# A change to a kernel

A Trainium2 kernel in raw Bass. Each change is traced through the code before it is run; then its result is given, and at the end why.

## The inputs

From the reference program:

~~~python
D_MODEL = 1024
BATCH = 1
SEQ = 512
DEPTH = 2
DEC_BATCH = 1
DEC_SEQ = 32
PAST_LEN = 512
CHUNK = 64
N_MIXERS = 2
N_GLA = (DEPTH + 1) // 2
N_DIFF = DEPTH // 2
GLA_HEADS = 4
GLA_DK = D_MODEL // 2 // GLA_HEADS
GLA_DV = D_MODEL // GLA_HEADS
GLA_RANK = 16
GLA_TAU = 16.0
GLA_IN = 2 * GLA_HEADS * GLA_DK + 2 * GLA_HEADS * GLA_DV + GLA_RANK
DIFF_HEADS = D_MODEL // 128
DIFF_HD = 64
DIFF_DV = 2 * DIFF_HD
DIFF_IN = DIFF_HEADS * (4 * DIFF_HD + DIFF_DV)
Q_BLOCK = 128
D_FF = 2816
CONV_W = 3
EPS = 1e-6
kernel_name = 'hybrid_gla_diffattn_convffn_stream_step'
~~~

The reference program's inputs, by name, type and shape:

~~~text
x_prompt: float32 [1, 512, 1024]
x_sample: float32 [1, 32, 1024]
state_gla: float32 [1, 1, 4, 128, 256]
cache_diff_k: float32 [1, 1, 512, 8, 2, 64]
cache_diff_v: float32 [1, 1, 512, 8, 128]
state_ffn_conv: float32 [2, 1, 2, 5632]
c_prompt: float32 [1, 1024]
c_sample: float32 [1, 1024]
norm_mix: float32 [2, 1024]
norm_ffn: float32 [2, 1024]
w_ada: float32 [2, 1024, 6144]
b_ada: float32 [2, 6144]
gla_w_in: float32 [1, 1024, 3088]
gla_w_alpha: float32 [1, 16, 512]
gla_b_alpha: float32 [1, 512]
gla_norm: float32 [1, 256]
gla_w_out: float32 [1, 1024, 1024]
diff_w_in: float32 [1, 1024, 3072]
diff_q_norm: float32 [1, 64]
diff_k_norm: float32 [1, 64]
diff_lambda: float32 [1, 4, 64]
diff_norm: float32 [1, 128]
diff_w_out: float32 [1, 1024, 1024]
ffn_w_in: float32 [2, 1024, 5632]
ffn_conv_w: float32 [2, 3, 5632]
ffn_conv_b: float32 [2, 5632]
ffn_w_out: float32 [2, 2816, 1024]
~~~

## The kernel

This version passes the check below. Parts that the changes do not touch are left out, as marked.

~~~python
import math
from contextlib import ExitStack
import concourse.bass as bass
from concourse import mybir
F32 = mybir.dt.float32
F32R = mybir.dt.float32r
BF16 = mybir.dt.bfloat16
U32 = mybir.dt.uint32
ALU = mybir.AluOpType
ACT = mybir.ActivationFunctionType
AX_X = mybir.AxisListType.X
P = 128
# ... lines 13 to 15 left out
BC = 256
D = 1024
KT = D // P
TP, TS = 512, 32
T = TP + TS
HALF = T // 2
# ... lines 22 to 25 left out
GH, DK, DV = 4, 128, 256
# ... lines 27 to 30 left out
FF = 2816
FT = FF // P
# ... lines 33 to 36 left out
NPAIR = DH // 2
SCALE = HD ** -0.5
LAM_INIT = 0.8 - 0.6 * math.exp(-0.3)
W = T + 2
CH = [6, 6, 6, 4]
C0 = [0, 6, 12, 18]
CMAX = 6
# ... lines 44 to 47 left out
GLA_RIDERS, FFN_RIDERS, LAST_RIDERS = list(range(8, 20)), list(range(20, 44)), list(range(44, 48))
ROW_RIDERS = GLA_RIDERS + FFN_RIDERS + LAST_RIDERS
GLA_ROWS_DONE = 4 * len(GLA_RIDERS)
FIRST_GATES_DONE, FFN_ROWS_DONE, ROWS_DONE = GLA_ROWS_DONE + 16, GLA_ROWS_DONE + 4 * len(FFN_RIDERS), 4 * len(ROW_RIDERS)
# ... lines 52 to 57 left out
for _name, _k in [("c", 2 * KT), ("norm_g", 4 * KT), ("b_ada", DEPTH * 6 * KT), ("gla_g", 2), ("d_gain", 1), ("q_gain", 1), ("k_gain", 1),
                  ("conv", 6 * DEPTH * 2 * FT)]:
# ... lines 60 to 63 left out
CST = {}
_n = 0
for _name, _k in [("ident", P), ("sel", 2), ("cmask", P), ("bones", P), ("selm", 2 * TS), ("fold", TS), ("smask", TS), ("isc0", 1), ("isc1", 1)]:
# ... lines 67 to 72 left out
    for kind, c in FFN_ORDER:
# ... lines 74 to 81 left out
BL = stream_blocks()
BN = {name: n for n, name in enumerate(BL)}
NB = len(BL)
# ... lines 85 to 89 left out
KA = 2 * (NPAIR - 1)
KMAJOR = [("qk", 0), ("gout", 0)]
QUAD = [("down", 0, 3, b) for b in range(4)]
# ... lines 93 to 98 stand in the diff
UNITS = []
for _b, _name in enumerate(BL):
    if _name[0] in ROW_KINDS:
        UNITS += [(_b, r, None) for r in range(NR)]
    elif _name[0] == "doutB":
        UNITS += [(_b, m, half) for half in range(2) for m in range(KT)]
    elif _name == QUAD[0]:
# ... lines 106 to 117 stand in the diff
    last, counts, small, turn = {}, {True: 0, False: 0}, 0, 0
    for u, (n, t, half) in enumerate(UNITS):
        kind = BL[n][0]
        if BL[n] in PAIRED:
# ... lines 122 to 125 left out
        elif BL[n] in KMAJOR:
            b = u - FIRST_U[n]
        elif kind in ("qk", "v", "r"):
            b = GLA_BANKS[turn % 3]
            turn += 1
        elif kind in ("dq", "dk", "dv", "doutA"):
            b = small % 2
# ... lines 133 to 138 stand in the diff
        prev.append(last.get(b))
        last[b] = u
    evac_no = [0] * len(UNITS)
    for n, name in enumerate(BL):
        if name[0] == "up" and name in PAIRED:
            us = BU[n] if name not in PAIR_OF else [BU[n][i] for i in (0, 2, 1, 3)]
        elif name in PAIR_OF:
# ... lines 146 to 159 stand in the diff
SHARED = (BN[QUAD[1]], BN[QUAD[3]])
ON_THIRD = {BN[("up", 0, 0, 0)]: BN[("v", GH - 1)], BN[("dk", 0)]: BN[("up", 0, 0, 0)], BN[("doutB", 0)]: BN[("dv", NPAIR - 1)]}
def place_weights():
    hi, hi_prev, low, low_prev = [], [], [], []
# ... lines 164 to 184 left out
HI_AT, HI_PREV, LOW_AT, LOW_PREV = place_weights()
def loaded_at(n):
    if n in SHARED:
        return 3 + SHARED.index(n), 16
    return LOW_AT[n][0], 16 * sum(LOW_AT[i][0] == LOW_AT[n][0] for i in range(n + 1) if i not in SHARED)
# ... lines 190 to 203 left out
block_units = lambda name: BU[BN[name]]
# ... lines 205 to 222 left out
UNIT_ORDER = [(0, 0), (0, 1), (0, 2), (0, 3), (None, NPR), (1, 3), (1, 2), (1, 1), (1, 0)]
# ... lines 224 to 229 stand in the diff
DOUT_B = list(range(FIRST_U[BN[("doutB", 0)]], LAST_U[BN[("doutB", 0)]] + 1))
TAIL_A = 4
def diff_fill(p):
    us = block_units(("dv", p))[2:]
    if p + 1 < NPAIR:
        us = us + block_units(("dk", p + 1)) + block_units(("dq", p + 1)) + block_units(("dv", p + 1))[:2]
        steps = DIFF_STEPS
    else:
        us = us + DOUT_A[:-TAIL_A]
# ... lines 239 to 241 left out
class Steps:
    def __init__(self, eng, sem):
        self.eng, self.sem, self.n = eng, sem, 0
    def then(self, ins):
        self.n += 1
        ins.then_inc(self.sem, 1)
        self.eng.wait_ge(self.sem, self.n)
def hybrid_stream_step(nc, A, O):
    ctx = ExitStack()
    with ctx:
        def sb(name, shape, dt=F32, c=ctx):
            return c.enter_context(nc.sbuf_tensor(name, shape, dt))
        def sem(name):
            return ctx.enter_context(nc.semaphore(name))
        ps = ctx.enter_context(nc.psum_tensor("ps", [P, 8, 512], F32))
        xT = sb("xT", [P, KT, T])
        h_hi = sb("h_hi", [P, KT, T], F32R)
        h_lo = sb("h_lo", [P, KT, T], F32R)
        raw = ExitStack()
        w_raw = sb("w_raw", [P, 3, KT * BC], c=raw)
# ... lines 262 to 278 stand in the diff
        w_third = sb("w_third", [P, KT * BC], F32R)
        pro = ExitStack()
# ... lines 281 to 314 left out
        act_hi = sb("act_hi", [P, 2, CMAX, W], F32R, c=f)
        act_lo = sb("act_lo", [P, 2, CMAX, W], F32R, c=f)
        new_conv = sb("new_conv", [P, 2 * FT, 4], c=f)
# ... lines 318 to 325 stand in the diff
        od_lo = sb("od_lo", [P, KA, T], F32R, c=d)
# ... lines 327 to 357 left out
        def hi_cols(n, c0, c1):
            slot, at = HI_AT[n]
            return w_third[:, at + c0:at + c1] if slot == 2 else w_hi[:, slot, at + c0:at + c1]
        def low_cols(t, n, c0, c1):
            slot, at = LOW_AT[n]
            return t[:, slot, at + c0:at + c1]
# ... lines 364 to 369 stand in the diff
        def product_at(i):
            b, c, _, _ = RIDER_AT[i]
            return b, slice(c, c + BC)
# ... lines 373 to 376 left out
        vec_in, cst_in, conv_in, masks_in = sem("vec_in"), sem("cst_in"), sem("conv_in"), sem("masks_in")
# ... lines 378 to 380 left out
        w_in = [sem("w_in%d" % i) for i in range(5)]
        v_raw_in = sem("v_raw_in")
        a_in = [sem("a_in%d" % i) for i in range(2)]
        crow_in, crow_one, crow_ok, arow_ok, bias_ok = (sem(x) for x in ("crow_in", "crow_one", "crow_ok", "arow_ok", "bias_ok"))
# ... lines 385 to 392 left out
        w_hi_ok, w_lo_ok = sem("w_hi_ok"), sem("w_lo_ok")
        unit_done, evac_a, evac_d = sem("unit_done"), sem("evac_a"), sem("evac_d")
# ... lines 395 to 397 left out
        sq_ok, acc_ok, sums_ok, rstd_ok = sem("sq_ok"), sem("acc_ok"), sem("sums_ok"), sem("rstd_ok")
        xs_ok, h_hi_ok, h_ok = sem("xs_ok"), sem("h_hi_ok"), sem("h_ok")
        dve_step, act_step = sem("dve_step"), sem("act_step")
        aw_hi_ok, aw_ok, alow_ok, al_one, alT_ok, att_zero = (sem(x) for x in ("aw_hi_ok", "aw_ok", "alow_ok", "al_one", "alT_ok", "att_zero"))
        logit_ok, lsp_ok, logit_out, b_ok, exp_ok, qkd_ok = (sem(x) for x in (
            "logit_ok", "lsp_ok", "logit_out", "b_ok", "exp_ok", "qkd_ok"))
        kd_turned, kd_out, att_ok, att_out = (sem(x) for x in ("kd_turned", "kd_out", "att_ok", "att_out"))
        u_ok, s_ok, o_ok, o_out, o_root, on_ok, on_turned, gated = (sem(x) for x in (
# ... lines 406 to 411 stand in the diff
            "sc_ok", "mx_ok", "p_ok", "a_ok", "a_turned", "a_out", "av_ok", "av_out"))
        ort_ok, od_ok, od_turned, od_hi_ok, od_out = (sem(x) for x in ("ort_ok", "od_ok", "od_turned", "od_hi_ok", "od_out"))
        freed = lambda u: (evac_a if on_act(u) else evac_d, U_EVAC[u])
        block = ctx.enter_context(nc.Block())
        @block.sync
        def _(sp):
            def load(n):
# ... lines 419 to 425 stand in the diff
                if m not in RAW_AFTER:
                    return
                i = RAW_AFTER[m]
                if i:
                    sp.wait_ge(unit_done, LAST_U[RAW_FREED[i]] + 1)
                sp.dma_start(v_raw[:, :], A["wst"][ROW_BLOCKS[i]]).then_inc(v_raw_in, 16)
            def ada_load(i):
                sp.dma_start(a_pro[:, i, :, :], A["ada_p"][i].rearrange("p (k c) -> p k c", c=BC)).then_inc(pro_in[i], 16)
# ... lines 434 to 465 left out
            for n in range(3, NB):
# ... lines 467 to 478 left out
                if done == ("down", 0, 2, 0) or done == ("down", 1, 2, 0):
                    l = done[1]
                    sp.wait_ge(up_ok, (l + 1) * 2 * FT)
                    sp.dma_start(O[8][l], new_conv[:, :, :]).then_inc(nc_stored, 16)
                if done == ("down", 0, 3, 3):
                    sp.wait_ge(act_ok, FT)
# ... lines 485 to 491 stand in the diff
            for i in range(2):
                sp.wait_ge(s_stored[i], 16 * GH)
                sp.wait_ge(k_stored[i], 16 * NPAIR // 2)
                sp.wait_ge(v_stored[i], 24 * NPAIR)
        @block.gpsimd
        def _(pool):
# ... lines 498 to 565 left out
                pool.wait_ge(v_stored[i], 24 * NPAIR)
            rows_in()
# ... lines 568 to 580 stand in the diff
                hi, lo = w_parts(n)
                if kind == "doutB":
                    c, s = slice(t % 2 * P, (t % 2 + 1) * P), slice(half * HALF, (half + 1) * HALF)
# ... lines 584 to 589 left out
                if kind == "down":
                    s = slice(0, HALF) if half == 0 else slice(HALF, W)
                    x_hi, x_lo = act_hi[:, BL[n][2] % 2, k, s], act_lo[:, BL[n][2] % 2, k, s]
                elif kind == "doutA":
                    s = slice(half * HALF, (half + 1) * HALF)
                    x_hi, x_lo = od_hi[:, k, s], od_lo[:, k, s]
                else:
                    s = slice(half * HALF, (half + 1) * HALF)
                    x_hi, x_lo = h_hi[:, k, s], h_lo[:, k, s]
                return (ps[:, U_BANK[u], 0:s.stop - s.start], hi[:, k, c], lo[:, k, c], x_hi, x_lo)
            def bank_free(u):
                if U_PREV[u] is not None:
                    pe.wait_ge(*freed(U_PREV[u]))
# ... lines 603 to 612 left out
            def unit(u):
                n = UNITS[u][0]
                if u == FIRST_U[n]:
                    pe.wait_ge(w_lo_ok, n + 1)
                bank_free(u)
                if BL[n][0] in ROW_KINDS and UNITS[u][1] == NPR:
                    sample_rows(u)
                    return
                kt = block_kt(n) if BL[n][0] != "doutB" else KT - KA
                for k in range(kt):
                    if u in (DOUT_A[0], DOUT_B[0]):
                        kk = k + (KA if u == DOUT_B[0] else 0)
                        pe.wait_ge(od_out, 3 * (kk // 2) + (kk % 2 + 1 if kk >= KA - 2 else 3))
                    if u in (DOUT_A[1], DOUT_B[1]) and k == 0:
                        pe.wait_ge(od_out, 3 * (NPAIR if u == DOUT_B[1] else NPAIR - 1))
                    ins = three(*unit_terms(u, k), k == 0, k == kt - 1)
                ins.then_inc(unit_done, 1)
            def units(us):
                for u in us:
                    unit(u)
# ... lines 633 to 826 left out
            def gla_slot(h):
# ... lines 828 to 857 left out
                last = h == GH - 1
# ... lines 859 to 874 left out
            units(block_units(("gout", 1)))
            us = pair_units(("gout", 2))
# ... lines 877 to 889 stand in the diff
                            stats(2, 0)
                            units(QUAD_UNITS[10:16])
# ... lines 892 to 894 left out
            def head_sums(p, idx):
# ... lines 896 to 898 left out
                src = (sq, sqq)[which]
# ... lines 900 to 976 left out
            def values(gu):
                p, i = divmod(gu, NU)
                j, r = UNIT_ORDER[i]
                s = p % 2
                b6 = value_bank(gu)
                pe.wait_ge(a_out, gu + 1)
                if b6 == 7:
                    pe.wait_ge(av_out, gu)
                    pe.wait_ge(hlog_ok, min(6 * p + (11 if i == NU - 3 else 12), 6 * NPAIR))
                    if p:
                        pe.wait_ge(od_out, 3 * p)
                if j in (None, 0):
                    pe.wait_ge(*freed(block_units(("dv", p))[r]))
                if j is None:
                    for b in range(NPAST + 1):
                        for jj in range(2):
                            e = slice(jj * EV, (jj + 1) * EV)
                            v = vc[:, s, b, e] if b < NPAST else vd[:, s, NPR, e]
                            ins = mm(ps[jj * TS:(jj + 1) * TS, 6, 0:EV], aT[:, gu % 2, b * 2 * TS + jj * TS:b * 2 * TS + (jj + 1) * TS], v,
                                     start=(b == 0), stop=(b == NPAST), skip_group_check=True)
                    for jj in range(2):
                        ins = mm(ps[jj * TS:(jj + 1) * TS, 6, EV:2 * EV], fold, vd[:, s, NPR, jj * EV:(jj + 1) * EV], start=True, stop=True,
                                 skip_group_check=True)
                else:
                    for b in range(r + 1):
                        ins = mm(ps[:, b6, 0:EV], aT[:, gu % 2, b * P:(b + 1) * P], vd[:, s, b, j * EV:(j + 1) * EV], start=(b == 0), stop=(b == r))
                ins.then_inc(av_ok, 1)
# ... lines 1004 to 1047 left out
        def _(act):
            step = Steps(act, act_step)
            A_ = act.activation
            def split(n, part=None):
# ... lines 1052 to 1058 stand in the diff
                c0, c1 = (0, m) if part is None else (part * m // 2, (part + 1) * m // 2)
# ... lines 1060 to 1065 stand in the diff
                    act.wait_ge(evac_d, U_EVAC[square_unit(which, m, 1 if half is None else half)])
                    if m >= 2:
# ... lines 1068 to 1333 left out
            def head_in(u, t, l, tile):
                act.wait_ge(unit_done, u + 1)
                act.wait_ge(conv_ok, 2 * l + 2 + max(l * 2 * FT, tile - 1))
                act.copy(up[:, t, 2:2 + HALF], ps[:, U_BANK[u], 0:HALF]).then_inc(evac_a, 1)
            def ffn(l):
                tile = l * 2 * FT
                gates_done = l * FT
                ub = 0
                act.wait_ge(conv_in, 16)
                for kind, c in FFN_ORDER:
                    if kind == "down":
# ... lines 1345 to 1354 stand in the diff
                        j = b % 2
                        for t in range(2):
# ... lines 1357 to 1368 stand in the diff
                            act.copy(x[:, TP + 2:TP + 4], conv_c[:, 6 * l + 4:6 * l + 6, ft])
                            ends = b1[:, PB - 2:PB - 2 + 2 * TS].rearrange("p (g t) -> p g t", g=2)[:, :, 0:2]
                            act.copy(new_conv[:, ft, :].rearrange("p (g t) -> p g t", g=2), ends).then_inc(evac_a, 1)
                            act.wait_ge(evac_a, U_EVAC[u1])
# ... lines 1373 to 1385 stand in the diff
            def head_norms(p, idx):
# ... lines 1387 to 1524 left out
        def _(dve):
            step = Steps(dve, dve_step)
            TT, STT = dve.tensor_tensor, dve.scalar_tensor_tensor
            def low(n, part=None):
                if n >= NB:
                    return
                m = block_kt(n) * BC
                dve.wait_ge(w_hi_ok, n + 1)
                if n:
                    dve.wait_ge(w_lo_ok, n)
                c0, c1 = (0, m) if part is None else (part * m // 2, (part + 1) * m // 2)
# ... lines 1536 to 1541 stand in the diff
                bias = b_ada[:, 0, 0:2 * KT].rearrange("p (t k) -> p t k", t=2)[:, :, i, None].broadcast_to([P, 2, 2])
                TT(ada_pairs(ada)[:, :, i, :], ps[:, bank, c:c + 4].rearrange("p (t g) -> p t g", g=2), bias, ALU.add).then_inc(ada_ok, 1)
# ... lines 1544 to 1688 left out
            def stream_unit(u, m, half, gate_row, junk_cols, u_before):
                l = gate_row // 6
                if u_before is not None:
                    dve.wait_ge(evac_d, U_EVAC[u_before])
                dve.wait_ge(unit_done, u + 1)
                src = ps[:, U_BANK[u], :]
                pieces = [(0, 0, HALF, 0)] if half == 0 else [(0, HALF, TP, 0), (1, TP, T, PB + junk_cols)]
                for grp, c0, c1, at in pieces:
# ... lines 1697 to 1702 stand in the diff
                    m = 2 * name[-1] + t
# ... lines 1704 to 1712 stand in the diff
            dve.wait_ge(const_ok, 2)
            for b in range(4):
                dve.tensor_copy(h_lo[:, 0, b * P:(b + 1) * P], ones[:, :]).then_inc(warm_ok, 1)
            dve.memset(c_st[:, :, :], 0.0).then_inc(c_zero, 1)
# ... lines 1717 to 1880 left out
            def ffn(l):
                before = {0: ("gout",), 1: ("doutB",)}[l]
                tile = l * 2 * FT
                gates_done = l * FT
# ... lines 1885 to 1889 left out
                for t in range(2):
                    dve.memset(up[:, t, 0:2], 0.0).then_inc(conv_ok, 1)
                for kind, c in FFN_ORDER:
                    if kind == "down":
                        if c == 0:
# ... lines 1895 to 1900 stand in the diff
                        before = ("down", l, c)
                        continue
# ... lines 1903 to 1917 stand in the diff
                                gates_done += 1
# ... lines 1919 to 1924 stand in the diff
                        ub += 1
# ... lines 1926 to 2085 left out
def _layout(inputs):
# ... lines 2087 to 2095 left out
    wst = np.zeros((NB, P, KT * BC), np.float32)
    for n, name in enumerate(BL):
        kind, i = name[0], name[1]
# ... lines 2099 to 2110 left out
        elif kind in ("dq", "dk", "dv"):
            c0 = ("dq", "dk", "dv").index(kind) * D + i * BC
            w = dw[:, c0:c0 + BC]
        elif kind == "up":
            _, l, c, b = name
            c0 = (b % 2) * FF + (C0[c] + 2 * (b // 2)) * P
            w = f("ffn_w_in")[l][:, c0:c0 + BC]
# ... lines 2118 to 2123 stand in the diff
    A["aw"] = np.ascontiguousarray(gw[:, 2 * NQ + 2 * NV:].reshape(KT, P, RANK).transpose(1, 0, 2))
    A["w_alpha"] = np.concatenate([f("gla_w_alpha")[0], f("gla_w_alpha")[0], f("gla_b_alpha")], axis=0)
# ... lines 2126 to 2154 left out
    part = lambda name: cst[:, CST[name][0]:CST[name][0] + CST[name][1]]
# ... lines 2156 to 2198 left out
~~~

## The check

Each version is built for the chip and then run in the instruction-level simulator with its race detector on. The run must end, and the outputs must be finite and agree with the reference within bounds. A version can fail by a data race, a semaphore race, a deadlock, NaN or inf, wrong values, a read of memory that it has not written, or a refusal by the build. The simulator fills memory that was never written with NaN and refuses most reads of bytes that still belong to an earlier tile.

## Change 1, to the kernel above

~~~diff
--- before.py
+++ after.py
@@ -93,6 +93,18 @@
 PAIRS = [(("gout", 2), ("gout", 3)), (("dk", 0), ("dq", 0))]
 PAIRS += [(("up", l, 0, 0), ("up", l, 0, 1)) for l in range(DEPTH)]
 PAIR_OF = {a: b for a, b in PAIRS}
+SEVEN = [("down", 1, c, b) for c in range(3) for b in range(4)]
+SEVEN_K = {BN[name]: k for k, name in enumerate(SEVEN)}
+GROUPS = [BN[("down", 1, c, 0)] for c in range(3)]
+KQ = 3
+QC = KQ * P
+PLACE = {"A11": 0, "A12": 1, "A21": 2, "A22": 3, "S2": 2, "S4": 3, "S1": 4}
+SEVEN_BANKS = [{"a": 4, "b": 5, "g": 6}, {"a": 3, "b": 7, "g": 2}]
+SEVEN_SUM = {1: "a", 2: "a", 3: "g", 4: "b", 5: "g", 6: "b", 7: "b"}
+SEVEN_OUT = {2: (0, 1), 3: (0, 0), 4: (1, 1), 5: (1, 0), 6: (0, 0), 7: (1, 0)}
+SEVEN_COLS = [slice(0, HALF + 2), slice(HALF, T + 2)]
+SEVEN_HEAD = [(0, 5), (0, 2), (0, 6), (0, 3)]
+SEVEN_TURN = [[(i, 1), (i - 1, 7), (i, 5), (i, 2), (i - 1, 4), (i, 6), (i, 3)] for i in range(1, 4)]
 PAIRED = [x for pair in PAIRS for x in pair]
 PAIR_BANKS = [7, 6, 0, 1, 2, 3, 4, 5]
 block_kt = lambda n: CH[BL[n][2]] if BL[n][0] == "down" else KA if BL[n][0] == "doutA" else KT
@@ -106,12 +118,44 @@
         UNITS += [(n, t, half) for half in range(2) for n in range(_b, _b + 4) for t in range(2)]
     elif _name in PAIR_OF:
         UNITS += [(n, t, half) for half in range(2) for n in (_b, _b + 1) for t in range(2)]
-    elif _name not in PAIR_OF.values() and _name not in QUAD:
+    elif _b + 1 in GROUPS:
+        UNITS += [(_b, 0, 0), (_b, 0, 1), (_b, 1, 0), (_b + 1, 1, None), (_b, 1, 1)]
+        UNITS += [(_b + 1 + i, p, None) for i, p in sum(SEVEN_TURN, SEVEN_HEAD)]
+    elif _b - 4 in GROUPS:
+        UNITS += [(_b, 0, 0), (_b - 1, 7, None), (_b, 0, 1), (_b - 1, 4, None), (_b, 1, 0), (_b, 1, 1)]
+    elif _name not in PAIR_OF.values() and _name not in QUAD and _name not in SEVEN:
         UNITS += [(_b, t, half) for t in range(2) for half in range(2)]
 BU = [sorted((u for u in range(len(UNITS)) if UNITS[u][0] == n), key=lambda u: (UNITS[u][1], UNITS[u][2] or 0)) for n in range(NB)]
 FIRST_U, LAST_U = [min(us) for us in BU], [max(us) for us in BU]
 def unit_at(name, t, half):
     return BU[BN[name]][2 * t + half]
+def seven_unit(n, p):
+    return BU[n][p - 1]
+def slots_done(n):
+    return seven_unit(n, 3) if n in SEVEN_K else LAST_U[n]
+def vector_order():
+    out = []
+    for c, n0 in enumerate(GROUPS):
+        e = lambda i, p: out.append(seven_unit(n0 + i, p))
+        for p in (5, 6, 2, 7, 3):
+            e(0, p)
+        for i in range(1, 4):
+            if i > 1:
+                e(i - 1, 7)
+                e(i - 1, 3)
+            e(i, 5)
+            e(i, 2)
+            e(i - 1, 4)
+            e(i, 6)
+        us = BU[n0 + 4] if BL[n0 + 4][0] == "down" else [None] * 4
+        e(3, 3)
+        out.append(us[0])
+        e(3, 7)
+        out.append(us[1])
+        e(3, 4)
+        out += us[2:]
+    out = [u for u in out if u is not None]
+    return out + [u for b in range(1, 4) for u in BU[BN[("down", 1, 3, b)]]]
 GLA_BANKS = [7, 0, 1]
 def place_units():
     bank, prev = [], []
@@ -133,6 +177,10 @@
             small += 1
         elif BL[n] in QUAD:
             b = (u - FIRST_U[BN[QUAD[0]]]) % 4
+        elif n in SEVEN_K:
+            b = SEVEN_BANKS[SEVEN_K[n] % 2][SEVEN_SUM[t]]
+        elif kind in ("up", "down"):
+            b = BU[n].index(u) % 4
         else:
             b = (u - FIRST_U[n]) % 4
         bank.append(b)
@@ -146,14 +194,19 @@
             us = range(FIRST_U[n], FIRST_U[n] + 8)
         elif name == QUAD[0]:
             us = range(FIRST_U[n], FIRST_U[n] + 16)
-        elif name in PAIRED or name in QUAD:
+        elif name in PAIRED or name in QUAD or name[0:2] == ("down", 1):
             us = []
+        elif n + 1 in GROUPS or n - 4 in GROUPS:
+            us = BU[n]
         else:
             us = range(FIRST_U[n], LAST_U[n] + 1)
         for u in us:
             on_act = BL[UNITS[u][0]][0] in ACT_KINDS
             counts[on_act] += 1
             evac_no[u] = counts[on_act]
+    for u in vector_order():
+        counts[False] += 1
+        evac_no[u] = counts[False]
     return bank, prev, evac_no
 U_BANK, U_PREV, U_EVAC = place_units()
 head_bank = lambda p, idx: 6 if (p == 0 and idx in (1, 3)) or (p and idx == 5) else 7
@@ -224,6 +277,7 @@
 NU = len(UNIT_ORDER)
 APART = (NU - 3, NU - 2, NU - 1)
 value_bank = lambda gu: 7 if gu % NU in APART else 6
+SUM_SPLITS = {(1, 1, 3, 0): (1, 3), (1, 1, 3, 1): (2, 4), (1, 2, 3, 0): (1, 3), (1, 2, 3, 1): (2, 4), (1, 3, 1, 1): (1, 3), (1, 3, 2, 0): (2, 4)}
 def fill_units(slot):
     return [u for name in GLA_FILL[slot] for u in block_units(name)]
 DOUT_A = [u for b in range(4) for u in block_units(("doutA", b))]
@@ -262,17 +316,27 @@
         raw.close()
         w_lo = sb("w_lo", [P, 3, KT * BC], F32R)
         w_hi = sb("w_hi", [P, 2, KT * BC], F32R)
+        t_one = ExitStack()
+        t_hi3 = sb("t_hi3", [P, 3, KQ, HALF + 2], F32R, c=t_one)
+        t_one.close()
         a_raw = sb("a_raw", [P, 2, DC])
         a_part = sb("a_part", [P, 4, BC])
         cst = sb("cst", [P, NCST])
         vec = sb("vec", [P, NVEC])
         ones = sb("ones", [P, P])
         eps = sb("eps", [P, 1])
-        c_st = sb("c_st", [P, KT, 32])
         ada = sb("ada", [P, DEPTH, 6 * KT, 2])
         gain = sb("gain", [P, KT, 2])
+        t_two = ExitStack()
+        t_raw1 = sb("t_raw1", [P, KQ, HALF + 2], c=t_two)
+        t_two.close()
+        t_three = ExitStack()
+        t_lo1 = sb("t_lo1", [P, KQ, HALF + 2], F32R, c=t_three)
+        t_hi1 = sb("t_hi1", [P, KQ, HALF + 2], F32R, c=t_three)
+        t_three.close()
         sq = sb("sq", [P, 2, T])
         acc = sb("acc", [P, T])
+        c_st = sb("c_st", [P, KT, 32])
         rows_raw = ExitStack()
         v_raw = sb("v_raw", [P, KT * BC], c=rows_raw)
         rows_raw.close()
@@ -318,8 +382,19 @@
         up = sb("up", [P, 2, W + 2], c=f)
         cv1 = sb("cv1", [P, 2, W], c=f)
         cv = sb("cv", [P, 2, 2, W], c=f)
+        t_four = ExitStack()
+        t_raw3 = sb("t_raw3", [P, 3, KQ, HALF + 2], c=t_four)
+        t_four.close()
+        t_five = ExitStack()
+        t_lo3 = sb("t_lo3", [P, 3, KQ, HALF + 2], F32R, c=t_five)
+        hi_more = sb("hi_more", [P, QC], F32R, c=t_five)
+        t_five.close()
         c_row = sb("c_row", [P, 2, DC], c=f)
         a_prod = sb("a_prod", [P, DC], c=f)
+        s_raws = ExitStack()
+        s_raw = sb("s_raw", [P, 6, QC], c=s_raws)
+        s_raws.close()
+        s_lo = sb("s_lo", [P, 6, QC], F32R, c=f)
         f.close()
         d = ExitStack()
         od_hi = sb("od_hi", [P, KA, T], F32R, c=d)
@@ -364,6 +439,22 @@
         def w_parts(n):
             m = block_kt(n) * BC
             return tuple(w.rearrange("p (k c) -> p k c", c=BC) for w in (hi_cols(n, 0, m), low_cols(w_lo, n, 0, m)))
+        def place(t, n, q):
+            return low_cols(t, n, PLACE[q] * QC, (PLACE[q] + 1) * QC)
+        def seven_hi(n, q):
+            if q in ("S3", "A22"):
+                i = 2 * (SEVEN_K[n] % 3) + (q == "A22")
+                return w_third[:, i * QC:(i + 1) * QC] if i < 5 else hi_more[:, :]
+            return hi_cols(n, PLACE[q] * QC, (PLACE[q] + 1) * QC)
+        def seven_extra(t, n, q):
+            return t[:, 2 * (SEVEN_K[n] % 3) + (q == "A22"), :]
+        def seven_lo(n, q):
+            return seven_extra(s_lo, n, q) if q in ("S3", "A22") else place(w_lo, n, q)
+        t_raw = {1: t_raw3[:, 0], 2: t_raw3[:, 1], 3: t_raw3[:, 2], 4: t_raw1}
+        t_lo = {1: t_lo3[:, 0], 2: t_lo3[:, 1], 3: t_lo3[:, 2], 4: t_lo1}
+        t_hi = {1: t_hi3[:, 0], 2: t_hi3[:, 1], 3: t_hi3[:, 2], 4: t_hi1}
+        def act_part(t, c, kh, half):
+            return t[:, c % 2, kh * KQ:(kh + 1) * KQ, SEVEN_COLS[half]]
         sq_flat = sq[:, :, :].rearrange("p a t -> p (a t)")
         c_gla = [a_part[:, :, :].rearrange("p a b -> p (a b)"), sq_flat[:, 0:D]]
         prod_gla = oT[:, KT - 2:KT, :].rearrange("p k t -> p (k t)")[:, 0:D]
@@ -406,6 +497,8 @@
             "u_ok", "s_ok", "o_ok", "o_out", "o_root", "on_ok", "on_turned", "gated"))
         up_ok, conv_ok, silu_ok, prod_ok, act_hi_ok, act_ok = (sem(x) for x in (
             "up_ok", "conv_ok", "silu_ok", "prod_ok", "act_hi_ok", "act_ok"))
+        s_sum_ok, s_hi_ok, s_lo_ok, seeded = sem("s_sum_ok"), sem("s_hi_ok"), sem("s_lo_ok"), sem("seeded")
+        t_step, t_sum_ok, t_hi_ok, t_lo_ok = sem("t_step"), sem("t_sum_ok"), sem("t_hi_ok"), sem("t_lo_ok")
         lam_ok, lam_exp = sem("lam_ok"), sem("lam_exp")
         hsum_ok, hlog_ok, hinv_ok, heads_ok = (sem(x) for x in ("hsum_ok", "hlog_ok", "hinv_ok", "heads_ok"))
         sc_ok, mx_ok, p_ok, a_ok, a_turned, a_out, av_ok, av_out = (sem(x) for x in (
@@ -419,7 +512,7 @@
                 if n >= NB:
                     return
                 if LOW_PREV[n] is not None:
-                    sp.wait_ge(unit_done, LAST_U[LOW_PREV[n]] + 1)
+                    sp.wait_ge(unit_done, slots_done(LOW_PREV[n]) + 1)
                 m = block_kt(n) * BC
                 sp.dma_start(low_cols(w_raw, n, 0, m), A["wst"][n, :, 0:m]).then_inc(w_in[loaded_at(n)[0]], 16)
             def raw_load(m):
@@ -485,7 +578,7 @@
                     sp.wait_ge(nc_stored, 16)
                     sp.dma_start(lam_in[:, :, :], A["lam"].partition_broadcast(P)).then_inc(lam_loaded, 16)
             for m in range(KT):
-                sp.wait_ge(evac_d, U_EVAC[FIRST_U[BN[("down", 1, 3, m // 2)]] + 2 * (m % 2) + 1])
+                sp.wait_ge(evac_d, U_EVAC[unit_at(("down", 1, 3, m // 2), m % 2, 1)])
                 sp.dma_start(O[0][:, m, :], xT[:, m, :]).then_inc(out_done, 16)
             sp.wait_ge(out_done, 16 * KT)
             sp.wait_ge(nc_stored, 16 * DEPTH)
@@ -568,13 +661,52 @@
             sum_tiles(3)
             for n in range(len(GLA_RIDERS) + len(FFN_RIDERS), len(ROW_RIDERS)):
                 row_load(n)
+            step = Steps(pool, t_step)
+            ptt = pool.tensor_tensor
+            def act_sums(c):
+                if c:
+                    pool.wait_ge(unit_done, LAST_U[GROUPS[c - 1] + 3] + 1)
+                else:
+                    pool.wait_ge(arow_ok, ROWS_DONE)
+                pool.wait_ge(act_ok, FT + C0[c] + CH[c])
+                hi = lambda kh, half: f32(act_part(act_hi, c, kh, half))
+                lo = lambda kh, half: f32(act_part(act_lo, c, kh, half))
+                whole = lambda i: t_raw[i][:, :, :]
+                step.then(ptt(whole(3), hi(0, 0), lo(0, 0), ALU.add))
+                step.then(ptt(whole(1), whole(3), hi(0, 1), ALU.subtract))
+                ptt(whole(1), whole(1), lo(0, 1), ALU.subtract).then_inc(t_sum_ok, 1)
+                step.then(ptt(whole(2), hi(1, 0), lo(1, 0), ALU.add))
+                ptt(whole(3), whole(2), whole(3), ALU.subtract).then_inc(t_sum_ok, 1)
+                pool.wait_ge(t_sum_ok, 4 * c + 2)
+                ptt(whole(2), whole(2), whole(1), ALU.subtract).then_inc(t_sum_ok, 1)
+                pool.wait_ge(t_sum_ok, 4 * c + 3)
+                step.then(ptt(whole(4), hi(1, 1), whole(2), ALU.subtract))
+                ptt(whole(4), whole(4), lo(1, 1), ALU.add).then_inc(t_sum_ok, 1)
+            def weight_sums(n):
+                k = SEVEN_K[n]
+                slot, count = loaded_at(n)
+                pool.wait_ge(w_in[slot], count)
+                raw_ = lambda q: place(w_raw, n, q)
+                ptt(raw_("S1"), raw_("A21"), raw_("A22"), ALU.add).then_inc(s_sum_ok, 1)
+                if k >= 3:
+                    pool.wait_ge(unit_done, seven_unit(BN[SEVEN[k - 3]], 4) + 1)
+                ptt(seven_extra(s_raw, n, "S3"), raw_("A11"), raw_("A21"), ALU.subtract).then_inc(s_sum_ok, 1)
+                pool.wait_ge(s_sum_ok, 4 * k + 2)
+                ptt(raw_("S2"), raw_("A22"), seven_extra(s_raw, n, "S3"), ALU.subtract).then_inc(s_sum_ok, 1)
+                pool.wait_ge(s_sum_ok, 4 * k + 3)
+                pool.wait_ge(s_lo_ok, 5 * k + 2)
+                ptt(raw_("S4"), raw_("A12"), raw_("S2"), ALU.subtract).then_inc(s_sum_ok, 1)
+            for c in range(3):
+                act_sums(c)
+                for i in range(4):
+                    weight_sums(GROUPS[c] + i)
         @block.tensor
         def _(pe):
             mm = pe.matmul
-            def three(out, lhs_hi, lhs_lo, rhs_hi, rhs_lo, first, last):
-                mm(out, lhs_hi, rhs_hi, start=first, stop=False)
-                mm(out, lhs_hi, rhs_lo, start=False, stop=False)
-                return mm(out, lhs_lo, rhs_hi, start=False, stop=last)
+            def three(out, lhs_hi, lhs_lo, rhs_hi, rhs_lo, first, last, skip=False):
+                mm(out, lhs_hi, rhs_hi, start=first, stop=False, skip_group_check=skip)
+                mm(out, lhs_hi, rhs_lo, start=False, stop=False, skip_group_check=skip)
+                return mm(out, lhs_lo, rhs_hi, start=False, stop=last, skip_group_check=skip)
             def unit_terms(u, k):
                 n, t, half = UNITS[u]
                 kind = BL[n][0]
@@ -877,13 +1009,68 @@
             units(us[0:5])
             stats(1, 0)
             units(us[5:8])
+            def product(n, p):
+                k, c, u = SEVEN_K[n], BL[n][2], seven_unit(n, p)
+                if p == 1:
+                    if n in GROUPS:
+                        pe.wait_ge(act_ok, FT + C0[c] + CH[c])
+                    if k == 0:
+                        for i in range(2):
+                            bank_free(seven_unit(n + i, 6))
+                            mm(ps[:, SEVEN_BANKS[i]["b"], 0:HALF + 2], h_hi[:, 0, 0:P], h_hi[:, 0, 0:HALF + 2], start=True, stop=True)
+                    pe.wait_ge(s_lo_ok, 5 * k + 1)
+                    bank_free(u)
+                elif p == 5:
+                    if n in GROUPS:
+                        pe.wait_ge(t_lo_ok, 4 * (c + 1))
+                    pe.wait_ge(s_lo_ok, 5 * k + 3)
+                    bank_free(u)
+                elif p == 2:
+                    pe.wait_ge(s_lo_ok, 5 * k + 4)
+                    pe.wait_ge(seeded, k + 1)
+                elif p == 3:
+                    pe.wait_ge(s_lo_ok, 5 * k + 5)
+                    pe.wait_ge(evac_d, U_EVAC[seven_unit(n, 5)])
+                elif p == 7:
+                    pe.wait_ge(w_lo_ok, n + 1)
+                    pe.wait_ge(evac_d, U_EVAC[seven_unit(n, 6)])
+                elif p == 4:
+                    pe.wait_ge(evac_d, U_EVAC[seven_unit(n, 7)])
+                w = {1: "A11", 2: "A12", 3: "S4", 4: "A22", 5: "S1", 6: "S2", 7: "S3"}[p]
+                t = {4: 4, 5: 1, 6: 2, 7: 3}.get(p)
+                if t:
+                    x_hi, x_lo = t_hi[t][:, :, :], t_lo[t][:, :, :]
+                else:
+                    x_hi, x_lo = (act_part(x, c, *{1: (0, 1), 2: (1, 1), 3: (1, 0)}[p]) for x in (act_hi, act_lo))
+                hi, lo = seven_hi(n, w), seven_lo(n, w)
+                for i in range(KQ):
+                    cols = slice(i * P, (i + 1) * P)
+                    ins = three(ps[:, U_BANK[u], 0:HALF + 2], hi[:, cols], lo[:, cols], x_hi[:, i, :], x_lo[:, i, :],
+                                p in (1, 5) and i == 0, i == KQ - 1, True)
+                ins.then_inc(unit_done, 1)
             def ffn(l):
                 for kind, c in FFN_ORDER:
-                    if kind == "down":
+                    if kind == "down" and not (l and c < 3):
                         pe.wait_ge(act_ok, l * FT + C0[c] + CH[c])
                     for b in range(CH[c] if kind == "up" else D // BC):
                         name = (kind, l, c, b)
-                        if name in PAIR_OF and kind == "up":
+                        n = BN[name]
+                        us = block_units(name)
+                        if n in SEVEN_K:
+                            continue
+                        if n + 1 in GROUPS:
+                            units(us[0:3])
+                            product(n + 1, 1)
+                            unit(us[3])
+                            for i, p in sum(SEVEN_TURN, SEVEN_HEAD):
+                                product(n + 1 + i, p)
+                        elif n - 4 in GROUPS:
+                            unit(us[0])
+                            product(n - 1, 7)
+                            unit(us[1])
+                            product(n - 1, 4)
+                            units(us[2:4])
+                        elif name in PAIR_OF and kind == "up":
                             first_pair(1 + 2 * l, name)
                         elif name == QUAD[0]:
                             units(QUAD_UNITS[0:10])
@@ -1052,7 +1239,7 @@
                 if n >= NB:
                     return
                 if HI_PREV[n] is not None:
-                    act.wait_ge(unit_done, LAST_U[HI_PREV[n]] + 1)
+                    act.wait_ge(unit_done, slots_done(HI_PREV[n]) + 1)
                 slot, count = loaded_at(n)
                 act.wait_ge(w_in[slot], count)
                 m = block_kt(n) * BC
@@ -1060,6 +1247,35 @@
                 ins = act.copy(hi_cols(n, c0, c1), low_cols(w_raw, n, c0, c1))
                 if part != 0:
                     ins.then_inc(w_hi_ok, 1)
+            def split_both(n):
+                act.wait_ge(unit_done, slots_done(HI_PREV[n]) + 1)
+                slot, count = loaded_at(n)
+                act.wait_ge(w_in[slot], count)
+                act.copy(hi_cols(n, 0, 2 * QC), low_cols(w_raw, n, 0, 2 * QC)).then_inc(s_hi_ok, 1)
+            def split_a22(n):
+                k = SEVEN_K[n]
+                if k >= 3:
+                    act.wait_ge(unit_done, seven_unit(BN[SEVEN[k - 3]], 4) + 1)
+                act.copy(seven_hi(n, "A22"), place(w_raw, n, "A22")).then_inc(s_hi_ok, 1)
+            def split_sums(n, qs):
+                k = SEVEN_K[n]
+                for q in qs:
+                    act.wait_ge(s_sum_ok, 4 * k + {"S1": 1, "S3": 2, "S2": 3, "S4": 4}[q])
+                    src = seven_extra(s_raw, n, q) if q == "S3" else place(w_raw, n, q)
+                    act.copy(seven_hi(n, q), src).then_inc(w_hi_ok if q == "S4" else s_hi_ok, 1)
+            def split_seven(n):
+                split_both(n)
+                split_a22(n)
+                split_sums(n, ("S1", "S3", "S2"))
+            def seed(n):
+                k = SEVEN_K[n]
+                bank = SEVEN_BANKS[k % 2]
+                act.wait_ge(unit_done, seven_unit(n, 1) + 1)
+                act.wait_ge(*freed(U_PREV[seven_unit(n, 6)]))
+                act.copy(ps[:, bank["b"], 0:HALF + 2], ps[:, bank["a"], 0:HALF + 2]).then_inc(seeded, 1)
+            def act_sum_hi(c, i):
+                act.wait_ge(t_sum_ok, 4 * c + {1: 1, 3: 2, 2: 3, 4: 4}[i])
+                act.copy(t_hi[i][:, :, :], t_raw[i][:, :, :]).then_inc(t_hi_ok, 1)
             def square(which, m, half=None):
                 c = PIECE_COLS[half]
                 if which:
@@ -1345,10 +1561,22 @@
                         if l == 0 and c == 3:
                             squares_of_quad()
                             continue
+                        if l and c < 3:
+                            n0 = GROUPS[c]
+                            split_seven(n0 + 2)
+                            split_sums(n0 + 2, ("S4",))
+                            seed(n0 + 2)
+                            split_seven(n0 + 3)
+                            split_sums(n0 + 3, ("S4",))
+                            seed(n0 + 3)
+                            split(n0 + 4, 0)
+                            split(n0 + 4, 1)
+                            split(n0 + 5)
+                            continue
                         for b in range(D // BC):
                             split(BN[(kind, l, c, b)] + 2)
                         continue
-                    if c >= 2:
+                    if c >= 2 and l == 0:
                         act.wait_ge(unit_done, LAST_U[BN[("down", l, c - 2, 3)]] + 1)
                     for b in range(CH[c]):
                         n = BN[(kind, l, c, b)]
@@ -1357,12 +1585,20 @@
                             ft = j * FT + C0[c] + 2 * (b // 2) + t
                             u0, u1 = BU[n][2 * t:2 * t + 2]
                             x = up[:, t, :]
+                            closing = n + 1 in GROUPS
                             if BL[n] not in PAIR_OF:
                                 head_in(u0, t, l, tile)
                             elif t == 0:
                                 head_in(u0, 0, l, tile)
                                 head_in(BU[n][2], 1, l, tile)
+                            if closing and t == 0:
+                                split_sums(n + 1, ("S4",))
+                            if closing and t == 1:
+                                seed(n + 1)
                             act.wait_ge(unit_done, u1 + 1)
+                            if closing and t == 1:
+                                split_both(n + 2)
+                                split_a22(n + 2)
                             b1 = ps[:, U_BANK[u1], :]
                             act.copy(x[:, 2 + HALF:2 + TP], b1[:, 0:PB])
                             act.copy(x[:, TP + 4:T + 4], b1[:, PB:HALF])
@@ -1373,13 +1609,24 @@
                             A_(cv1[:, t, :], x[:, 0:W], ACT.Identity, scale=conv_c[:, 6 * l, ft:ft + 1],
                                bias=conv_c[:, 6 * l + 3, ft:ft + 1]).then_inc(up_ok, 1)
                             tile += 1
-                            if t == (0 if BL[n] in PAIR_OF else 1):
+                            for i in SUM_SPLITS.get((l, c, b, t), ()):
+                                act_sum_hi(c - 1, i)
+                            if t == 1 and closing:
+                                split_sums(n + 2, ("S1", "S3", "S2"))
+                            elif t == 1 and n + 2 in GROUPS:
+                                split_seven(n + 2)
+                            elif t == (0 if BL[n] in PAIR_OF else 1):
                                 split(n + 2)
                             if j:
                                 act.wait_ge(conv_ok, 2 * l + 2 + tile)
                                 A_(cv[:, 1, t, :], cv[:, 1, t, :], ACT.Silu).then_inc(silu_ok, 1)
                                 gates_done += 1
+                                if closing and t == 1:
+                                    split_sums(n + 2, ("S4",))
+                                    seed(n + 2)
                                 act.wait_ge(prod_ok, gates_done)
+                                if l and c >= 2 and gates_done == l * FT + C0[c] + 1:
+                                    act.wait_ge(unit_done, LAST_U[BN[("down", l, c - 2, 3)]] + 1)
                                 act.copy(act_hi[:, c % 2, 2 * (b // 2) + t, :], cv[:, 0, t, :]).then_inc(act_hi_ok, 1)
                         ub += 1
             ffn(0)
@@ -1536,6 +1783,35 @@
                 ins = TT(low_cols(w_lo, n, c0, c1), low_cols(w_raw, n, c0, c1), f32(hi_cols(n, c0, c1)), ALU.subtract)
                 if part != 0:
                     ins.then_inc(w_lo_ok, 1)
+            def low_seven(n, part):
+                k = SEVEN_K[n]
+                if part == "A11":
+                    dve.wait_ge(s_hi_ok, 5 * k + 1)
+                    dve.wait_ge(s_sum_ok, 4 * k + 2)
+                    TT(place(w_lo, n, "A11"), place(w_raw, n, "A11"), f32(seven_hi(n, "A11")), ALU.subtract).then_inc(s_lo_ok, 1)
+                elif part == "A22":
+                    dve.wait_ge(s_hi_ok, 5 * k + 2)
+                    if k >= 3:
+                        dve.wait_ge(unit_done, seven_unit(BN[SEVEN[k - 3]], 4) + 1)
+                    TT(seven_lo(n, "A22"), place(w_raw, n, "A22"), f32(seven_hi(n, "A22")), ALU.subtract).then_inc(s_lo_ok, 1)
+                elif part == "S1":
+                    dve.wait_ge(s_hi_ok, 5 * k + 3)
+                    TT(place(w_lo, n, "S1"), place(w_raw, n, "S1"), f32(seven_hi(n, "S1")), ALU.subtract).then_inc(s_lo_ok, 1)
+                elif part == "A12":
+                    dve.wait_ge(s_hi_ok, 5 * k + 5)
+                    dve.wait_ge(s_sum_ok, 4 * k + 4)
+                    TT(low_cols(w_lo, n, QC, 3 * QC), low_cols(w_raw, n, QC, 3 * QC), f32(hi_cols(n, QC, 3 * QC)), ALU.subtract).then_inc(s_lo_ok, 1)
+                elif part == "S4":
+                    dve.wait_ge(w_hi_ok, n + 1)
+                    TT(place(w_lo, n, "S4"), place(w_raw, n, "S4"), f32(seven_hi(n, "S4")), ALU.subtract).then_inc(s_lo_ok, 1)
+                else:
+                    dve.wait_ge(s_hi_ok, 5 * k + 4)
+                    dve.wait_ge(s_sum_ok, 4 * k + 3)
+                    TT(seven_lo(n, "S3"), seven_extra(s_raw, n, "S3"), f32(seven_hi(n, "S3")), ALU.subtract).then_inc(w_lo_ok, 1)
+            def act_sum_lo(c, i):
+                dve.wait_ge(t_hi_ok, 4 * c + {1: 1, 3: 2, 2: 3, 4: 4}[i])
+                dve.wait_ge(t_sum_ok, 4 * c + {1: 3, 3: 2, 2: 4, 4: 4}[i])
+                TT(t_lo[i][:, :, :], t_raw[i][:, :, :], f32(t_hi[i][:, :, :]), ALU.subtract).then_inc(t_lo_ok, 1)
             def ada_add(i):
                 dve.wait_ge(ada_sel_ok, i + 1)
                 _, _, bank, c = RIDER_AT[i]
@@ -1697,6 +1973,48 @@
                     ins = STT(out=xT[:, m, c0:c1], in0=src[:, at:at + c1 - c0], scalar=ada[:, l, (gate_row % 6) * KT + m, grp:grp + 1],
                               in1=xT[:, m, c0:c1], op0=ALU.mult, op1=ALU.add)
                 ins.then_inc(evac_d, 1)
+            def seven_out(n, p):
+                c, b = BL[n][2:]
+                t, half = SEVEN_OUT[p]
+                if p in (3, 7):
+                    u_before = seven_unit(n, {3: 6, 7: 5}[p])
+                elif c == 0:
+                    u_before = DOUT_B[KT * half + 2 * b + t]
+                else:
+                    u_before = seven_unit(BN[("down", 1, c - 1, b)], {2: 2, 4: 4, 5: 7, 6: 3}[p])
+                stream_unit(seven_unit(n, p), 2 * b + t, half, 6 + 5, 2, u_before)
+            def seven_group(c):
+                n0 = GROUPS[c]
+                for i in range(1, 4):
+                    n = n0 + i
+                    if i > 1:
+                        seven_out(n - 1, 7)
+                        seven_out(n - 1, 3)
+                    if i < 3:
+                        seven_out(n, 5)
+                        low_seven(n, "S4")
+                        seven_out(n, 2)
+                        low_seven(n + 1, "A11")
+                        low_seven(n, "S3")
+                        low_seven(n + 1, "A22")
+                        seven_out(n - 1, 4)
+                        seven_out(n, 6)
+                        low_seven(n + 1, "S1")
+                        low_seven(n + 1, "A12")
+                    else:
+                        seven_out(n, 5)
+                        low_seven(n, "S4")
+                        low(n + 1, 0)
+                        seven_out(n, 2)
+                        low_seven(n, "S3")
+                        low(n + 1, 1)
+                        seven_out(n - 1, 4)
+                        seven_out(n, 6)
+                seven_out(n0 + 3, 3)
+                if BL[n0 + 4][0] == "up":
+                    low(n0 + 5)
+                    seven_out(n0 + 3, 7)
+                    seven_out(n0 + 3, 4)
             def stream_out(name, gate_row, junk_cols, before, rows=False):
                 for u in block_units(name):
                     n, t, half = UNITS[u]
@@ -1704,9 +2022,15 @@
                     u_before = None
                     if before == ("doutB",):
                         u_before = DOUT_B[KT * half + m]
+                    elif before == ("down", 1, 2):
+                        u_before = seven_unit(BN[("down", 1, 2, name[-1])], ((3, 2), (7, 4))[t][half])
                     elif before is not None:
                         u_before = unit_at(before + (name[-1],), t, half)
                     stream_unit(u, m, half, gate_row, junk_cols, u_before)
+                    if n - 4 in GROUPS and t == 0:
+                        if half == 0:
+                            low(n + 1)
+                        seven_out(n - 1, (7, 4)[half])
                     if rows and (t, half) != (1, 0):
                         ada_rows(FFN_ROWS_DONE)
                 low(BN[name] + 2)
@@ -1895,6 +2219,8 @@
                             dve.wait_ge(arow_ok, FIRST_GATES_DONE if l == 0 else ROWS_DONE)
                         if (l, c) == (0, 3):
                             quad_end(before)
+                        elif l and c < 3:
+                            seven_group(c)
                         else:
                             for b in range(D // BC):
                                 stream_out(("down", l, c, b), 6 * l + 5, 2, before, l == 0)
@@ -1903,15 +2229,35 @@
                     for b in range(CH[c]):
                         n = BN[(kind, l, c, b)]
                         j = b % 2
+                        closing = n + 1 in GROUPS
                         for t in range(2):
                             ft = j * FT + C0[c] + 2 * (b // 2) + t
+                            if closing and t == 1:
+                                if c == 1:
+                                    dve.wait_ge(arow_ok, ROWS_DONE)
+                                low_seven(n + 2, "A11")
+                                seven_out(n + 1, 5)
+                                low_seven(n + 2, "A22")
                             dve.wait_ge(up_ok, tile + 1)
                             x = up[:, t, :]
                             w = lambda i: conv_c[:, 6 * l + i, ft:ft + 1]
                             step.then(STT(out=cv1[:, t, :], in0=x[:, 1:W + 1], scalar=w(1), in1=cv1[:, t, :], op0=ALU.mult, op1=ALU.add))
                             STT(out=cv[:, j, t, :], in0=x[:, 2:W + 2], scalar=w(2), in1=cv1[:, t, :], op0=ALU.mult, op1=ALU.add).then_inc(conv_ok, 1)
                             tile += 1
-                            if t == (0 if BL[n] in PAIR_OF else 1):
+                            for i in SUM_SPLITS.get((l, c, b, t), ()):
+                                act_sum_lo(c - 1, i)
+                            if closing and t == 0:
+                                for q in ("A12", "S4", "S3"):
+                                    low_seven(n + 1, q)
+                            elif closing:
+                                seven_out(n + 1, 6)
+                                seven_out(n + 1, 2)
+                                low_seven(n + 2, "S1")
+                                low_seven(n + 2, "A12")
+                            elif t == 1 and n + 2 in GROUPS:
+                                for q in ("A11", "A22", "S1"):
+                                    low_seven(n + 2, q)
+                            elif t == (0 if BL[n] in PAIR_OF else 1):
                                 low(n + 2)
                             rows((2 if t == 0 and ub // 2 in LONG_PAIRS[l] else 1) if j == 0 and ub else int(j == 1 and t == 0))
                             if j:
@@ -1919,6 +2265,9 @@
                                 dve.wait_ge(silu_ok, gates_done)
                                 TT(cv[:, 0, t, :], cv[:, 1, t, :], cv[:, 0, t, :], ALU.mult).then_inc(prod_ok, 1)
                                 rows(1)
+                                if closing and t == 1:
+                                    seven_out(n + 1, 7)
+                                    seven_out(n + 1, 3)
                                 dve.wait_ge(act_hi_ok, gates_done)
                                 m = 2 * (b // 2) + t
                                 TT(act_lo[:, c % 2, m, :], cv[:, 0, t, :], f32(act_hi[:, c % 2, m, :]), ALU.subtract).then_inc(act_ok, 1)
@@ -2118,6 +2467,9 @@
         else:
             _, l, c, b = name
             w = f("ffn_w_out")[l][C0[c] * P:(C0[c] + CH[c]) * P, b * BC:(b + 1) * BC]
+        if name in SEVEN:
+            wst[n, :, 0:4 * QC] = w.reshape(2, KQ, P, 2, P).transpose(2, 3, 0, 1, 4).reshape(P, 4 * QC)
+            continue
         w = tiles(w)
         wst[n, :, 0:w.shape[1]] = w
     A["wst"] = wst
~~~

### Trace

1. The diff in order.
 - Constants: `SEVEN` names the 12 blocks ("down",1,c<3,b). `GROUPS`, `PLACE` and `SEVEN_BANKS` (4,5,6 / 3,7,2) support a seven-product scheme.
 - `UNITS`, `BU`, `vector_order`, `slots_done`, banks and evacuation numbers are reordered.
 - `SUM_SPLITS` schedules the splits of activation sums.
 - SBUF: `t_hi3`, `t_raw1`, `t_lo1`, `t_hi1`, `t_raw3`, `t_lo3` and `hi_more` overlay older buffers; `c_st` moves; `s_raw`/`s_lo` are new.
 - Address helpers `place`, `seven_hi`, `seven_lo`; semaphores `s_sum_ok`, `s_hi_ok`, `s_lo_ok`, `seeded`, `t_*`.
 - Sync: slot reuse waits for `slots_done`; the output store uses `unit_at`.
 - Pool: `act_sums` and `weight_sums`. TensorE: `product` and a new `ffn`. ScalarE: `split_*`, `seed`, `act_sum_hi`, and a moved `act_hi` wait. VectorE: `low_seven`, `act_sum_lo`, `seven_out`, `seven_group`, and `stream_out` changes. Layout: quadrant order in `wst`.

2. Algebra. Is the result the same product? With B11=(0,1), B12=(0,0), B21=(1,1), B22=(1,0), the pool forms T1=B12-B11, T3=B22-B12, T2=B22-T1 and t4=B21-T2. Weights: S1=A21+A22, S3=A11-A21, S2=A22-S3, S4=A12-S2. The outputs are (0,1)=P1+P2, (0,0)=(P1+P6)+(P5+P3), (1,0)=P5+(P1+P6+P7) and (1,1)=P1+P6+P7+P4, with P4 on the negated T4. These match Winograd's form.

3. Shapes. HALF=272, so `SEVEN_COLS` are 0:274 and 272:546, both 274 wide and under 512 fp32. `PLACE` ends at 5·384=1920 of 2048. In `w_third`, i<5 also ends at 1920, and index 5 goes to `hi_more`.

4. Does the ScalarE seed survive a matmul without start? The Trainium skill's PSUM page says engine writes leave the written-bits alone, and such a matmul adds where the bit is set. For k=0 a matmul into banks 5 and 7 after `bank_free(seven_unit(n + i, 6))` sets the bits; p6, p7 and p4 never start there. `up` units use `BU[n].index(u) % 4`, banks 0 to 3. P2 waits `seeded`, k+1, before it writes bank a, and it precedes P6 in the turn, so bank b is covered as well.

5. Weight quadrants. `w_lo` follows `raw.close()`, which makes it share `w_raw`'s bytes, so the low parts are taken in place. Low A11 waits `s_sum_ok` 4k+2, after S3 has read A11. S4 overwrites raw A22 only after `s_lo_ok` 5k+2. Low A12 covers A12 and S2 and waits `s_hi_ok` 5k+5 and `s_sum_ok` 4k+4. Each reader is ahead of its overwriter.

6. Early slot release. `slots_done` is p3, yet p7 and p4 come later. They read S3 and A22, held in `w_third`/`hi_more` and `s_lo`, outside the slot. Reuse of those after three blocks waits for p4 of k-3.

7. Evacuation order. `vector_order` starts a group 5,6,2,7,3. VectorE emits 5 before the convolution of t=1, then 6,2, then 7,3 after the product. For i=1 both give 5,2,(0)4,6. The numbers agree.

8. `t_*` overlays. `t_lo1` plus `t_hi1` take 6576 B over `sq` and `acc` (4352+2176=6528), spilling into the moved `c_st`. Every printed use of `c_st` is in the prologue. The constant DC is left out, so the extent of `t_hi3` over `a_raw`/`a_part` cannot be formed.

9. The semaphore `w_lo_ok`. The unchanged `low(n)` runs `dve.wait_ge(w_hi_ok, n + 1)` and, `if n:`, `dve.wait_ge(w_lo_ok, n)`, whatever `part` is; it increments only when `part != 0`. So `w_lo_ok` equals n when block n is about to start, one increment per block. TensorE's `pe.wait_ge(w_lo_ok, n + 1)` has the same count. In the seven blocks the increment moves to the "S3" branch: `...ALU.subtract).then_inc(w_lo_ok, 1)`.

10. First trip of `seven_group(0)`, i=1, n=n0+1: `seven_out(n,5)`, S4, `seven_out(n,2)`, low A11 of n+1, then S3 of n. Calls of `low_seven` have no wait on `w_lo_ok`, so nothing blocks. After it the count is n0+2. After i=2 it is n0+3.

11. Last trip, i=3, n=n0+3. The order is `seven_out(n, 5)`, `low_seven(n, "S4")`, `low(n + 1, 0)`, `seven_out(n, 2)`, `low_seven(n, "S3")`, `low(n + 1, 1)`. What does `low(n0+4, 0)` wait for? It needs `w_hi_ok` >= n0+5 and `w_lo_ok` >= n0+4. The first comes from ScalarE's `split(n0 + 4, 1)`, after `seed(n0 + 3)`; the printed waits there need p1 of n0+3 and earlier slot releases, and none needs the blocked VectorE step.

12. The second needs the increment of block n0+3. That is `low_seven(n0+3, "S3")`, two calls later on the same VectorE queue. At the wait the count is n0+3: ordinary blocks below n0, and S3 of n0, n0+1 and n0+2. Could another engine raise it? The printed increments of `w_lo_ok` are VectorE's alone, one per block, which leaves no room for a spare count. VectorE therefore waits on its own later instruction.

13. The consequence on other engines: `product` for p7 of n0+3 waits `w_lo_ok` n+1 and the evacuation of p6, and p2's evacuation is never issued. TensorE stops too, and the output stores on sync wait for ever. Every schedule meets it, since waits on one queue are executed in order.

14. Remaining places, briefly. `stream_out` calls `low(n + 1)` after the last S3, so that order is sound. The up branch's `low(n0+5)` also follows S3. `act_sum_lo` waits both the hi copy and the last pool reader of that sum. The tail of `place_weights` is left out, so slot packing behind S1 is not judged.

15. Weighing. The algebra, seeding and in-place splits close on printed lines. The wait in step 11 cannot be met on any schedule, at the first group of layer 1's down projection. The forecast is that the run stops in a deadlock of VectorE with itself, found by the build or the simulator.

Verdict before the run: it deadlocks (chance of passing: 4 in 100).

### Result

The version deadlocked.

~~~text
DeadlockException: Deadlock detected!
simulate(): machine quiescent with 6 timeline(s) still parked — deadlock:
  Core 0: DVE waits for an instruction of its own.
  Core 0: DVE is stuck at I-17751 (TensorTensor, kernel.py:1783): w_lo_ok (Sem149) is 86 and must be >= 87. DVE I-17758 (TensorTensor, kernel.py:1810) would add 1, but comes 5 instructions after this wait, on the same engine; 22 more instructions would add to it.
  Core 0: SP is stuck at I-289 (DMACopy, kernel.py:517): unit_done (Sem150) is 378 and must be >= 384. PE I-10314 (Matmult, kernel.py:709) would add 1, but comes 24 instructions after I-10290, where PE is stuck; 113 more instructions would add to it.
  Core 0: PL is stuck at I-721 (EventSemaphore, just before kernel.py:675): unit_done (Sem150) is 378 and must be >= 382. PE I-10314 (Matmult, kernel.py:709) would add 1, but comes 24 instructions after I-10290, where PE is stuck; 113 more instructions would add to it.
  Core 0: PE is stuck at I-10290 (EventSemaphore, just before kernel.py:707): w_lo_ok (Sem149) is 86 and must be >= 88. DVE I-17758 (TensorTensor, kernel.py:1810) would add 1, but comes 5 instructions after I-17751, where DVE is stuck; 22 more instructions would add to it.
  Core 0: ACT is stuck at I-14451 (EventSemaphore, just before kernel.py:1553): unit_done (Sem150) is 378 and must be >= 379. PE I-10314 (Matmult, kernel.py:709) would add 1, but comes 24 instructions after I-10290, where PE is stuck; 113 more instructions would add to it.
~~~

## Trying a fix

Steps 11 and 12 found this fault. With n0 = 83, DVE's wait for 87 at 86 is `low(n + 1, 0)`, and line 1810 is the "S3" increment of block 86. PE's 88 belongs to the first unit of block 87, ahead of step 13's p7.

~~~diff
--- before.py
+++ after.py
@@ -2005,7 +2005,7 @@
                         seven_out(n, 5)
                         low_seven(n, "S4")
+                        low_seven(n, "S3")
                         low(n + 1, 0)
                         seven_out(n, 2)
-                        low_seven(n, "S3")
                         low(n + 1, 1)
                         seven_out(n - 1, 4)
~~~

S3 of block n0+3 now precedes both halves of the next block, so their wait is met. Its own waits are already covered by S4's wait for `w_hi_ok`, because ScalarE splits S3 before S4. No count or space changes. The main risk is a second fault hidden behind the stop, such as a race in the overlays or in the later groups, which this run never reached. Chance of passing: 72 in 100.

The patched version passed the check.

The run confirms that with block n0+3's "S3" ahead of `low(n + 1, 0)` the stop is gone and no second fault stood behind it in the simulator; the patched version was not run on a chip. The patch cures the fault and keeps all of the change. It puts p2's evacuation and the first half of the next block's split behind the "S3" split. The printed i < 3 branch calls no `low`, so nothing there needs mending.

## Why change 1 failed

The deciding rule comes from the code and the message: a wait cannot be met by a later instruction of its own queue. The Trainium skill's PSUM page gives VectorE a strict FIFO queue, so a chip would hang too (not run). Before the change `low` both waited for the previous block's count and made its own block's increment, on the last part, so calls in block order always found the count they needed.

The trace in hindsight. The forecast of the trace was right, and steps 11 and 12 decided it.

Step 13 is false in where TensorE stops: it names "p7 of n0+3", but TensorE parks earlier, at the first unit of n0+4. It says "the output stores on sync wait for ever"; they are indeed never reached, but sync is parked before them, on a weight load that needs `unit_done` 384. Step 11 is incomplete: "the printed waits there need p1 of n0+3 and earlier slot releases" omits the evacuation wait in `seed`, which is met. Step 4 is too wide in "`up` units use `BU[n].index(u) % 4`": the paired `up` blocks take the earlier `BL[n] in PAIRED` branch and ("up", l, 0, 2) another earlier branch, but in layer 1 they are chunk 0's first three, ahead of k=0, so its conclusion stands.

The pass of the patched version settles, for the simulator, the algebra, the seeds and the overlays. Steps 8 and 14 had left the `a_raw` extent and the slot packing open, since they rest on left-out lines.

To carry over. When the increment of a per-block counter is moved to a different piece of the work, check every in-order call on that engine that still waits for the previous block's count, including half calls such as `low(n + 1, 0)` that wait without incrementing.
